# A change to a kernel

A Trainium2 kernel in raw Bass. Each change is traced through the code before it is run; then its result is given, and at the end why.

## The inputs

From the reference program:

~~~python
D_MODEL = 1024
BATCH = 1
SEQ = 1024
DEPTH = 1
DEC_BATCH = 8
DEC_SEQ = 1
PAST_LEN = 1024
PAGE_SIZE = 128
HEAD_DIM = 64
N_HEADS = 8
N_KV_HEADS = 2
GQA_GROUP = N_HEADS // N_KV_HEADS
WINDOW = 128
D_ATTN = N_HEADS * HEAD_DIM
D_KV = N_KV_HEADS * HEAD_DIM
D_LRU = 256
N_LRU_BLOCKS = 4
LRU_BLOCK = D_LRU // N_LRU_BLOCKS
LRU_CONV = 4
LRU_C = 8.0
D_SC = 256
SC_CONV = 3
D_MIX = D_ATTN + D_LRU + D_SC
D_IN = D_ATTN + 2 * D_KV + 2 * D_LRU + 3 * D_SC
D_FF = 2816
FFN_CONV = 3
EPS = 1e-6
kernel_name = "hymba_style_swa_rglru_shortconv_decoder_step"
_drawn_inputs = setup_inputs
def setup_inputs(seed: int = 0) -> dict:
    key = jax.random.key(seed)
    ks = jax.random.split(key, 32)
    nrm = jax.random.normal
    f32 = jnp.float32
    win = min(WINDOW, PAST_LEN)
    u = jax.random.uniform(ks[20], (DEPTH, D_LRU), f32, 0.9, 0.999)
    s = u ** (1.0 / LRU_C)
    lam = jnp.log(s) - jnp.log1p(-s)
    return {
        "x_prompt": nrm(ks[0], (BATCH, SEQ, D_MODEL), f32),
        "x_sample": nrm(ks[1], (DEC_BATCH, DEC_SEQ, D_MODEL), f32),
        "cache_k": nrm(ks[2], (DEPTH, DEC_BATCH, win, N_KV_HEADS, HEAD_DIM), f32),
        "cache_v": nrm(ks[3], (DEPTH, DEC_BATCH, win, N_KV_HEADS, HEAD_DIM), f32),
        "state_rglru": 0.5 * nrm(ks[4], (DEPTH, DEC_BATCH, D_LRU), f32),
        "state_lru_conv": 0.5 * nrm(ks[5], (DEPTH, DEC_BATCH, LRU_CONV - 1, D_LRU), f32),
        "state_sconv": 0.5 * nrm(ks[6], (DEPTH, DEC_BATCH, SC_CONV - 1, D_SC), f32),
        "state_ffn_conv": 0.5 * nrm(ks[7], (DEPTH, DEC_BATCH, FFN_CONV - 1, 2 * D_FF), f32),
        "g_mix": 1.0 + 0.02 * nrm(ks[8], (DEPTH, D_MODEL), f32),
        "w_in": nrm(ks[9], (DEPTH, D_MODEL, D_IN), f32) * D_MODEL ** -0.5,
        "sinks": 0.5 * nrm(ks[10], (DEPTH, N_HEADS), f32),
        "lru_conv_w": nrm(ks[11], (DEPTH, LRU_CONV, D_LRU), f32) * LRU_CONV ** -0.5,
        "lru_conv_b": 0.01 * nrm(ks[12], (DEPTH, D_LRU), f32),
        "lru_wa": nrm(ks[13], (DEPTH, N_LRU_BLOCKS, LRU_BLOCK, LRU_BLOCK), f32) * LRU_BLOCK ** -0.5,
        "lru_ba": 0.01 * nrm(ks[14], (DEPTH, D_LRU), f32),
        "lru_wi": nrm(ks[15], (DEPTH, N_LRU_BLOCKS, LRU_BLOCK, LRU_BLOCK), f32) * LRU_BLOCK ** -0.5,
        "lru_bi": 0.01 * nrm(ks[16], (DEPTH, D_LRU), f32),
        "lru_lambda": lam,
        "sc_conv_w": nrm(ks[17], (DEPTH, SC_CONV, D_SC), f32) * SC_CONV ** -0.5,
        "g_out": 1.0 + 0.02 * nrm(ks[18], (DEPTH, D_MIX), f32),
        "w_out": nrm(ks[19], (DEPTH, D_MIX, D_MODEL), f32) * D_MIX ** -0.5,
        "g_ffn": 1.0 + 0.02 * nrm(ks[21], (DEPTH, D_MODEL), f32),
        "w_up": nrm(ks[22], (DEPTH, D_MODEL, 2 * D_FF), f32) * D_MODEL ** -0.5,
        "ffn_conv_w": nrm(ks[23], (DEPTH, FFN_CONV, 2 * D_FF), f32) * FFN_CONV ** -0.5,
        "w_down": nrm(ks[24], (DEPTH, D_FF, D_MODEL), f32) * D_FF ** -0.5,
        "g_final": 1.0 + 0.02 * nrm(ks[25], (D_MODEL,), f32),
    }
def setup_inputs(seed=0):
    import zlib
    import numpy as np
    out = dict(_drawn_inputs(seed))
    spreads = {}
    factors = {'sinks': 8.0,
     'lru_ba': 8.0,
     'lru_bi': 8.0,
     'g_out': 29.919,
     'g_final': 21.907,
     'g_ffn': 7.19}
    for name, (base, spread) in spreads.items():
        noise = np.random.default_rng([zlib.crc32(name.encode()), seed]).standard_normal(out[name].shape)
        drawn = base * np.exp(spread * noise) if base else spread * noise
        out[name] = __import__('jax').numpy.asarray(drawn.astype(out[name].dtype))
    for name, factor in factors.items():
        out[name] = (out[name] * factor).astype(out[name].dtype)
    return out
~~~

## The kernel

This version passes the check below. Parts that the changes do not touch are left out, as marked.

~~~python
from contextlib import ExitStack
import numpy as np
import concourse.bass as bass
from concourse import mybir
F32 = mybir.dt.float32
F32R = mybir.dt.float32r
ALU = mybir.AluOpType
ACT = mybir.ActivationFunctionType
P = 128
D = 1024
KD = D // P
SEQ = 1024
NS = 8
T = SEQ + NS
NT = 3
TW = T // NT
LAST = TW - NS
HD = 64
G = 2
HG = 4
WIN = 128
NB = SEQ // WIN
FF = 2816
NF = FF // P
# ... lines 25 to 27 left out
MASKED = -1e30
C_LRU = 8.0
# ... lines 30 to 36 stand in the diff
LAST_SLOT0 = DOWN_SLOT0 + 2 * DOWNS
N_SLOTS = LAST_SLOT0 + 2
# ... lines 39 to 46 stand in the diff
Z_BLOCK = (0, 6, 7, 8, 9, 1, 2, 3, 4, 5, 10, 11, 13, 14, 12, 15)
FIRST_JOBS = tuple((s, t) for t in range(NT) for s in range(2))
FILL_JOB0 = NT * SC_SLOTS[0]
SB_JOB0 = NT * SB_SLOT0
X_SPLITS = NT * KD
OUT_JOB0 = NT * Z_SLOTS
UNITS = NB * G
FILLS = NT * 6 * KD // UNITS
FIRST_FILLS = 4
# ... lines 56 to 59 left out
FIN_GROUPS = [(t, g) for t in range(NT) for g in ((range(4), range(4, 8)) if t < NT - 1 else (range(4), range(4, 6), range(6, 7), range(7, 8)))]
FIN_POOL = KD - 2
FIN_ADDED = [(t, m) for t, g in FIN_GROUPS for m in g[1:]]
assert T % NT == 0 and TW % 2 == 0 and TW >= 256 and DOWN_SLOT0 % 4 == FFN_SLOT0 % 4 == 0
def pe_tasks():
    after, order = {}, []
    def put(place, name, reader):
        after.setdefault(place, []).append(name)
        order.append((name, reader))
# ... lines 69 to 83 left out
    put(OUT_JOB0, ("pv", UNITS - 2), "V")
    put(OUT_JOB0, ("norm", "A", 1), "A")
# ... lines 86 to 92 stand in the diff
SIDE = [name for name, _ in ORDER if name[0] == "sample" or name in (("norm", "A", 0), ("norm", "C", 0), ("norm", "A", 1))]
MAIN = [name for name, _ in ORDER if name not in SIDE]
SQ_STEPS = (("x", 0), ("x", 1), ("x", 2), ("B", 0), ("A", 0), ("C", 0), ("A", 1), ("C", 1), ("A", 2), ("C", 2))
def last_job(s):
    if s < 2:
        return FIRST_JOBS.index((s, NT - 1))
    if s < SB_SLOT0:
# ... lines 100 to 121 stand in the diff
    "p1": ("a11", "b11", "A", True), "p2": ("a12", "b21", "A", False),
    "p6": ("S2", "D2", "B", True), "p7": ("S3", "D3", "B", False), "p4": ("a22", "D4", "B", False),
    "p5": ("S1", "D1", "C", True), "p3": ("S4", "b22", "C", False),
# ... lines 125 to 152 stand in the diff
    return s + 1 if s < FFN_SLOT0 else s - 2 * NF + 1
def block_of(s):
# ... lines 155 to 161 stand in the diff
        return base + c if g == 0 else base + 4 + 6 * (g - 1) + (0, 1, 4, 5)[c]
    q = s - DOWN_SLOT0
# ... lines 164 to 185 left out
def build(nc, dram, outs):
    ctx = ExitStack()
    with ctx:
        def sb(name, shape, dt=F32):
            return ctx.enter_context(nc.sbuf_tensor(name, shape, dt))
        def sem(name):
            return ctx.enter_context(nc.semaphore(name))
        x_sb = sb("x_sb", [P, KD, T])
# ... lines 194 to 221 left out
        x2_sum = [att[:, o * TW:(o + 1) * TW] for o in (6, 0, 1)]
        x2_sq = [att[:, (7 + b) * TW:(8 + b) * TW] for b in range(2)]
# ... lines 224 to 278 left out
        PADC = SEQ + 2 + 3 * NS
        YC = PADC - 2
# ... lines 281 to 292 left out
        pad_g, tmp_g, tmp_u, y_g, y_u = scratch(PADC), scratch(YC), scratch(YC), scratch(T), scratch(T)
        pad_u = sb("pad_u", [P, PADC])[:, :]
        raw_view = [r[:, :] for r in raw] + [att[:, 3 * TW:3 * TW + KD * P]]
# ... lines 296 to 298 left out
        part_sum = [s_flat[:, i * HALF * P:(i + 1) * HALF * P] for i in range(len(SUMS))]
        stage = [s_flat[:, o:o + 2 * TW].rearrange("p (c t) -> p c t", c=2) for o in (0, 2 * TW)]
        act_d = nc.dram_tensor("act_d", [STORED, P, T], F32)
        x2_d = nc.dram_tensor("x2_d", [P, KD, T], F32)
        part_hi = {p: split_hi[e // 2][:, (e % 2) * HALF * P:(e % 2 + 1) * HALF * P] for e, p in enumerate(PART_HOME)}
        part_lo = {p: split_lo[e // 2][:, (e % 2) * HALF * P:(e % 2 + 1) * HALF * P] for e, p in enumerate(PART_HOME)}
        low, high = slice(0, HALF), slice(HALF, KD)
# ... lines 306 to 312 stand in the diff
            f"D{d + 2}": hx_lo[:, d * HALF:(d + 1) * HALF, :] for d in range(3)}
        x_f = {p: x_sb[:, k, t] for p, (k, t) in x_made.items()}
        psum = ctx.enter_context(nc.psum_tensor("psum", [P, 8 * 512], F32))
        job_ps = [psum[:, 512 * b:512 * b + TW] for b in range(3)]
        fin_ps = [psum[:, 512 * b:512 * b + TW] for b in FIN_BANK]
        bank = {c: psum[:, 512 * b:512 * b + TW] for c, b in BANK.items()}
# ... lines 319 to 325 left out
        raw_landed = [sem(f"raw_landed{r}") for r in range(RAW + 1)]
# ... lines 327 to 336 left out
        x2_sq_ready, x2_added = sem("x2_sq_ready"), sem("x2_added")
        x2_stored = [sem(f"x2_stored{t}") for t in range(NT)]
        x2_back = [sem(f"x2_back{t}") for t in range(NT)]
        x_part_made, x_hi_ready, x_ready = sem("x_part_made"), sem("x_hi_ready"), sem("x_ready")
        part_sum_ready, part_hi_ready, part_lo_ready = sem("part_sum_ready"), sem("part_hi_ready"), sem("part_lo_ready")
        product_done, read_by_act, read_by_dve = sem("product_done"), sem("read_by_act"), sem("read_by_dve")
        carried, state_out, tap_done, conv_done = sem("carried"), sem("state_out"), sem("tap_done"), sem("conv_done")
        w_hi_ready, w_lo_ready = sem("w_hi_ready"), sem("w_lo_ready")
        w0_landed, w0_hi_half, w0_lo_half = sem("w0_landed"), sem("w0_hi_half"), sem("w0_lo_half")
        h_hi_ready, h_ready = sem("h_hi_ready"), sem("h_ready")
        job_done, job_read = sem("job_done"), sem("job_read")
# ... lines 348 to 368 left out
        def tile(t):
            return slice(t * TW, (t + 1) * TW)
# ... lines 371 to 374 left out
        def f32(ap):
            return ap.bitcast(F32)
        block = ctx.enter_context(nc.Block())
        @block.sync
        def _(sp):
            w_dram = dram["w"]
            def load_slot(s):
                u, q = s - FFN_SLOT0, s - DOWN_SLOT0
                if RAW <= s < FFN_SLOT0 + RAW or q >= 4:
                    before = s - (RAW if s < DOWN_SLOT0 else 4)
                    sp.wait_ge(w_hi_ready, split_at(before))
                    sp.wait_ge(w_lo_ready, split_at(before))
# ... lines 387 to 393 stand in the diff
                sp.dma_start(act_d[n], act_f[0]).then_inc(act_stored, 16)
            def load_act(i):
# ... lines 396 to 402 stand in the diff
            for p in range(4):
                k = slice(2 * p, 2 * p + 2)
                if p < 2:
                    n = slice(p * KD * P // 2, (p + 1) * KD * P // 2)
                    sp.dma_start(raw[0][:, n], w_dram[Z_BLOCK[0]][:, n]).then_inc((w0_landed, raw_landed[0])[p], 16)
                sp.dma_start(x_sb[:, k, tile(0)], dram["x"][:, k, tile(0)]).then_inc(x0_landed[p], 16)
# ... lines 409 to 484 left out
        def _(pool):
# ... lines 486 to 498 left out
            def lo(s):
                pool.wait_ge(w_hi_ready, split_at(s))
                nc.gpsimd.tensor_tensor(split_lo[split_of(s)][:, :], raw_view[raw_of(s)],
                                        f32(split_hi[split_of(s)][:, :]), ALU.subtract).then_inc(w_lo_ready, 1)
            pool.wait_ge(h_ready, X_SPLITS)
            pool.wait_ge(w_lo_ready, 2)
# ... lines 505 to 508 left out
                                         base=0, pattern=[[1, WIN]], channel_multiplier=-1))
# ... lines 510 to 548 stand in the diff
                for c, pad in ((0, pad_g), (1, pad_u)):
                    if n:
                        pool.wait_ge(conv_done, 2 * (n - 1) + (2, 1)[c])
                        pool.wait_ge(state_out, 2 * (n - 1) + c + 1)
                    st = ffn_st[:, 16 * (2 * n + c):16 * (2 * n + c + 1)].rearrange("p (b k) -> p b k", b=NS)
                    nc.gpsimd.tensor_copy(samples(pad)[:, :, 0:2], st).then_inc(carried, 1)
                for c, pad in ((0, pad_g), (1, pad_u)):
                    pool.wait_ge(carried, 2 * n + c + 1)
                    pool.wait_ge(read_by_act, act_read(n, ("g", "u")[c]))
# ... lines 558 to 562 left out
            for t in range(NT - 1):
                ms = KD if t < NT - 2 else FIN_POOL
# ... lines 565 to 571 left out
        def _(act):
            link = Link(act, a_link)
            def hi(s):
                act.wait_ge(raw_landed[raw_of(s)], landed_at(s))
                q = s - DOWN_SLOT0
                before = split_before(s)
                if s < FFN_SLOT0 and before is not None:
                    act.wait_ge(job_done, last_job(before) + 1)
                elif 0 <= q < 4:
                    act.wait_ge(product_done, max(part_used(NF - 1, p) for p in PART_HOME[2 * q:2 * q + 2]))
                elif q >= 4:
                    act.wait_ge(half_done, before - DOWN_SLOT0 + 1)
                nc.scalar.activation(split_hi[split_of(s)][:, :], raw_view[raw_of(s)], ACT.Copy).then_inc(w_hi_ready, 1)
# ... lines 585 to 612 left out
            root(("norm", "x", 0), rstd[:, tile(0)], D)
# ... lines 614 to 616 left out
            root(("norm", "x", 1), rstd[:, tile(1)], D)
            root(("norm", "x", 2), rstd[:, tile(2)], D)
# ... lines 619 to 657 left out
                root(("norm", "B", t), rstd_b[:, tile(t)], 2 * P)
# ... lines 659 to 686 left out
            def square_c(t):
                act.wait_ge(job_read, SB_JOB0 + 2 * t + 2)
                if t:
                    act.wait_ge(task_done, done_at(("pv", UNITS - 1)))
                    act.wait_ge(task_done, done_at(("norm", "C", t - 1)))
                square(zb[:, 8:10, tile(t)], sq_c if t else sq_c0)
            def merged_c(t):
                act.wait_ge(cm_ready, t + 1)
                for k in range(2):
# ... lines 696 to 724 stand in the diff
                else:
                    block, half_ = divmod(("a11", "a12", "a21", "a22").index(name), 2)
                    s = FFN_SLOT0 + 2 * n + block
                    act.wait_ge(raw_landed[raw_of(s)], landed_at(s))
                    src = raw_view[raw_of(s)][:, half_ * HALF * P:(half_ + 1) * HALF * P]
                nc.scalar.activation(part_hi[name], src, ACT.Copy).then_inc(part_hi_ready, 1)
# ... lines 731 to 756 left out
            hi(OUT_SLOT0 + 2)
            root(("norm", "A", 1), rstd_a[1], HG * P)
# ... lines 759 to 766 stand in the diff
                if o == 4:
# ... lines 768 to 780 left out
                if o == 12:
                    root(("norm", "X", 0), rstd[:, tile(0)], D)
                if o == 17:
# ... lines 784 to 810 stand in the diff
                    act.wait_ge(conv_done, 2 * (n - 1) + (2, 1)[c])
                    act.wait_ge(state_out, 2 * (n - 1) + c + 1)
                pad, src = (pad_g, pad_u)[c], bank["EF"[c]]
                nc.scalar.activation(pad[:, 2 + 2 * TW:2 + SEQ], src[:, 0:LAST], ACT.Copy)
# ... lines 815 to 821 stand in the diff
                k = 3 * (2 * n + c)
                nc.scalar.activation((tmp_g, tmp_u)[c], (pad_g, pad_u)[c][:, 0:YC], ACT.Copy,
                                     scale=ffn_cw[:, k:k + 1]).then_inc(tap_done, 1)
            def silu(n):
                act.wait_ge(conv_done, 2 * n + 2)
                nc.scalar.activation(y_g, y_g, ACT.Silu).then_inc(silu_done, 1)
            def split_act(i):
                e = ENTRIES[i % len(ENTRIES)]
                act.wait_ge(act_landed[i % 2], 16 * (i // 2 + 1))
                if i < len(ENTRIES):
                    act.wait_ge(product_done, product_at(NF - 1, "p1" if i < 2 else "p2"))
                else:
                    act.wait_ge(half_done, 2 * (i - len(ENTRIES)) + 2)
# ... lines 835 to 858 stand in the diff
                    part(n + 1, "a11")
# ... lines 860 to 924 left out
        def _(dve):
# ... lines 926 to 936 left out
            def w_lo_ffn(s):
                dve.wait_ge(w_hi_ready, split_at(s))
                V.tensor_tensor(split_lo[split_of(s)][:, :], raw_view[raw_of(s)], f32(split_hi[split_of(s)][:, :]),
                                ALU.subtract).then_inc(w_lo_ready, 1)
# ... lines 941 to 971 left out
            reciprocal(("norm", "x", 0), rstd[:, tile(0)])
# ... lines 973 to 978 left out
            reciprocal(("norm", "x", 1), rstd[:, tile(1)])
            evac(2, k_sb)
            evac(3, x_pad[:, 3:])
            reciprocal(("norm", "x", 2), rstd[:, tile(2)])
# ... lines 983 to 1131 left out
                    reciprocal(("norm", "B", j - 28), rstd_b[:, tile(j - 28)])
# ... lines 1133 to 1210 left out
            def c_lo(t):
                dve.wait_ge(cm_ready, t + 1)
                dve.wait_ge(h_hi_ready, X_SPLITS + 2 * t + 2)
                for k in range(2):
                    ins = V.tensor_tensor(h_lo[:, 6 + k, tile(t)], c_out[k][:, tile(t)],
# ... lines 1216 to 1227 stand in the diff
                for k in ks:
                    ins = V.scalar_tensor_tensor(out=x_sb[:, k, tile(t)], in0=x_sb[:, k, tile(t)], scalar=gain_ffn[:, k:k + 1],
                                                 in1=rstd[:, tile(t)], op0=ALU.mult, op1=ALU.mult)
                ins.then_inc(x_part_made, 1)
            def x_diff(name, a, b, op):
                dve.wait_ge(x_part_made, X_MADE.index(name))
                V.tensor_tensor(x_f[name], x_f[a], x_f[b], op).then_inc(x_part_made, 1)
            def x_part_lo(name):
# ... lines 1236 to 1242 stand in the diff
                                ALU.add).then_inc(job_read, 1)
            for i in range(UNITS):
# ... lines 1245 to 1248 left out
                    reciprocal(("norm", "B", NT - 1), rstd_b[:, tile(NT - 1)])
# ... lines 1250 to 1284 left out
            sq_tree("A", 1, HG, sq_a01)
            w_lo_ffn(OUT_SLOT0 + 1)
# ... lines 1287 to 1303 stand in the diff
                if o < 2:
                    att_evac(UNITS - 2 + o)
# ... lines 1306 to 1334 left out
                    reciprocal(("norm", "X", 0), rstd[:, tile(0)])
                if o == 13:
# ... lines 1337 to 1361 stand in the diff
            def part_add(n, name):
                a, b = {"S1": ("a21", "a22"), "S2": ("a11", "S1"), "S3": ("a11", "a21"), "S4": ("a12", "S2")}[name]
                if name == "S1":
                    for s in (FFN_SLOT0 + 2 * n, FFN_SLOT0 + 2 * n + 1):
                        dve.wait_ge(raw_landed[raw_of(s)], landed_at(s))
                if b in SUMS:
                    dve.wait_ge(part_sum_ready, sum_at(n, b))
                right = part_sum[SUMS.index(b)] if b in SUMS else raw_part(n, b)
                V.tensor_tensor(part_sum[SUMS.index(name)], raw_part(n, a), right, ALU.add).then_inc(part_sum_ready, 1)
            def part_rest(n, name):
                dve.wait_ge(part_hi_ready, part_at(n, name))
                whole = part_sum[SUMS.index(name)] if name in SUMS else raw_part(n, name)
                V.tensor_tensor(part_lo[name], whole, f32(part_hi[name]), ALU.subtract).then_inc(part_lo_ready, 1)
            def read_v2(n):
                dve.wait_ge(product_done, product_at(n, "p6"))
                dve.wait_ge(read_by_act, act_read(n, "V1"))
                V.tensor_tensor(v2, v1, bank["B"], ALU.subtract).then_inc(read_by_dve, 1)
            def read_v3(n):
                dve.wait_ge(product_done, product_at(n, "p7"))
                V.tensor_tensor(v3, bank["B"], v1, ALU.subtract).then_inc(read_by_dve, 1)
            def read_c22(n):
                dve.wait_ge(product_done, product_at(n, "p5"))
                dve.wait_ge(read_by_dve, dve_read(n, "V3"))
                V.tensor_tensor(pad_u[:, 2 + TW:2 + 2 * TW], v3, bank["C"], ALU.subtract).then_inc(read_by_dve, 1)
            def read_c21(n):
                dve.wait_ge(product_done, product_at(n, "p4"))
                V.tensor_tensor(pad_u[:, 2:2 + TW], bank["B"], v1, ALU.subtract).then_inc(read_by_dve, 1)
            def read_c12(n):
                dve.wait_ge(product_done, product_at(n, "p3"))
                dve.wait_ge(read_by_dve, dve_read(n, "V2"))
                V.tensor_tensor(pad_g[:, 2 + TW:2 + 2 * TW], bank["C"], v2, ALU.add).then_inc(read_by_dve, 1)
            def tap_1(n, c):
                dve.wait_ge(tap_done, 2 * n + (2, 1)[c])
                pad, tmp, k = (pad_g, pad_u)[c], (tmp_g, tmp_u)[c], 3 * (2 * n + c) + 1
                link(V.scalar_tensor_tensor(out=tmp, in0=pad[:, 1:1 + YC], scalar=ffn_cw[:, k:k + 1], in1=tmp,
                                            op0=ALU.mult, op1=ALU.add))
            def tap_2(n, c):
                pad, tmp, y, k = (pad_g, pad_u)[c], (tmp_g, tmp_u)[c], (y_g, y_u)[c], 3 * (2 * n + c) + 2
# ... lines 1400 to 1410 left out
            def act_rest(i):
                e = ENTRIES[i % len(ENTRIES)]
                dve.wait_ge(act_hi_ready, i + 1)
                V.tensor_tensor(h_lo[:, e:e + 2, tile(0)], stage[i % 2], f32(h_hi[:, e:e + 2, tile(0)]), ALU.subtract).then_inc(act_split, 1)
            def last_rest(c):
                dve.wait_ge(last_hi_ready, c + 1)
                V.tensor_tensor(h_lo[:, 4 + c, :], act_f[c], f32(h_hi[:, 4 + c, :]), ALU.subtract).then_inc(last_split, 1)
            def down_evac(n):
                t, m = divmod(n % (NT * KD), KD)
                dve.wait_ge(down_done, n + 1)
                if n < NT * KD:
# ... lines 1422 to 1452 stand in the diff
                    part_add(n + 1, "S1")
                    part_rest(n + 1, "a11")
# ... lines 1455 to 1530 left out
        def _(pe):
# ... lines 1532 to 1594 left out
            def task(name):
                same = SIDE if name in SIDE else MAIN
                n = same.index(name)
                if n:
                    before = same[n - 1]
                    if name == ("pv", 0):
                        pe.wait_ge(read_v, read_at(("sample", 0)))
                    pe.wait_ge(read_a if ORDER[TASK[before]][1] == "A" else read_v, read_at(before))
                out_ps = side_ps if name in SIDE else task_ps
                kind = name[0]
                if kind == "norm":
                    _, which, t = name
                    if which == "X":
                        pe.wait_ge(x2_added, (KD - 1) * (t + 1))
                        total = x2_sum[t]
                    else:
                        pe.wait_ge(sq_sum_ready, SQ_STEPS.index((which, 0 if which == "B" else t)) + 1)
                        total = {"x": sq_x[t][:, 0, :], "B": sq_b[:, 0, tile(t)], "A": (sq_a if t > 1 else sq_a01)[:, 0, :],
                                 "C": (sq_c if t else sq_c0)[:, 0, :]}[which]
                    ins = mm(out_ps[:, 0:TW], ones[:, :], total, start=True, stop=True)
                if kind == "v":
                    for b in range(4):
                        n = 4 * name[1] + b
                        ins = nc.tensor.transpose(task_ps[:, b * P:(b + 1) * P], vT[:, n * WIN:(n + 1) * WIN], ident[:, :])
                if kind == "pv":
                    u = name[1]
                    n = u // 2
                    pe.wait_ge(probs_t_ready, u + 1)
                    blocks = [1] if n == 0 else [0, 1]
                    for b in blocks:
                        for g in range(G):
                            ins = mm(task_ps[g * HD:(g + 1) * HD, 0:2 * WIN], v_tok[:, n - 1 + b, g * HD:(g + 1) * HD],
                                     probs_t[:, b, 2 * g * WIN:2 * (g + 1) * WIN], start=(b == blocks[0]), stop=(b == 1))
                if kind == "sample":
                    sample(name[1]).then_inc(task_done, 1)
                    return
                ins.then_inc(task_done, 1)
# ... lines 1632 to 1686 left out
            for i in range(UNITS):
# ... lines 1688 to 1692 left out
                lo = FIRST_FILLS if i == 0 or early else 0
# ... lines 1694 to 1702 left out
                for name in AFTER.get(("late", i), []):
# ... lines 1704 to 1710 stand in the diff
                if j == 2:
                    pe.wait_ge(read_a, read_at(("norm", "A", 1)))
                if m == 0:
                    pe.wait_ge(h_ready, X_SPLITS + 2 * t + 1)
# ... lines 1715 to 1717 left out
                for k in range(KD):
                    if m == 0 and k == 6:
                        pe.wait_ge(h_ready, X_SPLITS + 2 * t + 2)
                    wh, wl = wslot(s, k)
                    xh, xl = xs(k)
# ... lines 1723 to 1725 left out
                ins.then_inc(job_done, 1)
                for name in AFTER.get(J, []):
# ... lines 1728 to 1746 stand in the diff
                    for p, (a, b) in enumerate(((wh, xh), (wh, xl), (wl, xh))):
                        ins = mm(bank[to], a, b, start=(fresh and k == p == 0),
                                 stop=(k == HALF - 1 and p == 2), skip_group_check=True)
                ins.then_inc(product_done, 1)
            def down_pair(i):
# ... lines 1752 to 1754 left out
                for m in range(KD):
# ... lines 1756 to 1765 left out
                    for kk in range(2):
                        wh, wl = wslot(s, kk * 4 + m % 4)
                        xh, xl = h_hi[:, e + kk, tile(0)], h_lo[:, e + kk, tile(0)]
# ... lines 1769 to 1773 left out
                        ins.then_inc(down_done, 1)
# ... lines 1775 to 1786 stand in the diff
                t, m = divmod(n, KD)
                g = fin_group(t, m)
                ms = FIN_GROUPS[g][1]
                if m != ms[-1]:
                    return
                if len(ms) > 1:
                    pe.wait_ge(fin_added, FIN_ADDED.index((t, m)) + 1)
# ... lines 1794 to 1828 left out
    cols = np.arange(2048)
# ... lines 1830 to 1883 left out
~~~

## The check

Each version is built for the chip and then run in the instruction-level simulator with its race detector on. The run must end, and the outputs must be finite and agree with the reference within bounds. A version can fail by a data race, a semaphore race, a deadlock, NaN or inf, wrong values, a read of memory that it has not written, or a refusal by the build. The simulator fills memory that was never written with NaN and refuses most reads of bytes that still belong to an earlier tile.

## Change 1, to the kernel above

~~~diff
--- before.py
+++ after.py
@@ -30,7 +30,8 @@
 RAW, SPLIT = 3, 2
 Z_SLOTS = 16
 OUT_SLOT0 = Z_SLOTS
-FFN_SLOT0 = OUT_SLOT0 + NT * KD
+OUT_SLOTS = 2 * KD
+FFN_SLOT0 = OUT_SLOT0 + OUT_SLOTS
 DOWN_PAIRS = NG - 1
 DOWNS = NT * DOWN_PAIRS
 DOWN_SLOT0 = FFN_SLOT0 + 2 * NF
@@ -39,8 +40,8 @@
 DOWN_BANK = (1, 2, 7, 3, 6, 4, 0, 5)
 FIN_BANK = (3, 6, 4, 5)
 FIN_FREE = (4, 5, 6, 8)
-POOL_SLOT0 = OUT_SLOT0 + 12
 HALF = KD // 2
+SPLIT_OUT = {1: 4, 2: 5, 3: 6, 4: 7, 9: 8, 10: 9, 11: 10, 12: 11, 17: 12, 18: 13, 19: 14, 20: 15}
 ENTRIES = (0, 2, 6)
 STORED = 2 * DOWN_PAIRS
 K_SLOT, LX_SLOTS, LG_SLOTS, V_SLOT, Q_SLOT0, SC_SLOTS, SU_SLOTS, SB_SLOT0 = 0, (1, 3), (2, 4), 5, 6, (10, 12), (11, 13), 14
@@ -86,7 +87,7 @@
     put(OUT_JOB0 + 1, ("pv", UNITS - 1), "V")
     for o, name in ((3, "C1"), (5, "A2"), (8, "C2"), (11, "X0"), (16, "X1")):
         put(OUT_JOB0 + o, ("norm", name[0], int(name[1])), "A")
-    put(("first", "p1"), ("norm", "X", 2), "A")
+    put(("first", "c12"), ("norm", "X", 2), "A")
     return after, order
 AFTER, ORDER = pe_tasks()
 TASK = {name: n for n, (name, _) in enumerate(ORDER)}
@@ -100,22 +101,28 @@
         return NT * (s + 1) - 1
     if s < Z_SLOTS:
         return OUT_JOB0 - 2 + s - SB_SLOT0
-    return OUT_JOB0 + s - OUT_SLOT0
+    return OUT_JOB0 + max(o for o in range(NT * KD) if out_slot(o) == s)
+def out_block(o):
+    t, i = divmod(o, KD)
+    return KD - 1 - i if t == 1 else i
+def out_slot(o):
+    t, i = divmod(o, KD)
+    return OUT_SLOT0 + (i, KD - 1 - i if i < HALF else KD + i - HALF, 3 * HALF - 1 - i if i < HALF else KD + i)[t]
 def split_of(s):
     if s in (SPLIT, SPLIT + 1):
         return s
     if s in (SB_SLOT0, SB_SLOT0 + 1):
         return 2 + s - SB_SLOT0
-    if OUT_SLOT0 <= s < FFN_SLOT0 - 4:
-        return (1, 0, 2, 3)[(s - OUT_SLOT0) % 4]
-    if FFN_SLOT0 - 4 <= s < FFN_SLOT0:
-        return (s - OUT_SLOT0) % 4
+    if OUT_SLOT0 <= s < FFN_SLOT0:
+        return (1, 0, 2, 3, 1, 0, 2, 3, 3, 2, 0, 1, 1, 0, 2, 3)[s - OUT_SLOT0]
     if s >= FFN_SLOT0:
         return s % 4
     return s % SPLIT
 def split_before(s):
     return max((r for r in range(s) if split_of(r) == split_of(s)), default=None)
 PARTS = ("a11", "S2", "a12", "S3", "S1", "a21", "a22", "S4")
+FIRST_PARTS = ("a12", "a11", "a21", "a22")
+SECOND_PARTS = ("S2", "S3", "S1", "S4", "a11", "a12", "a21", "a22")
 PART_HOME = ("a11", "S2", "a12", "S3", "S1", "a21", "a22", "S4")
 SUMS = ("S1", "S2", "S3", "S4")
 PRODUCTS = {
@@ -125,28 +132,41 @@
     "g1": ("a11", "t2a", "E", True), "g2": ("a12", "t2b", "E", False),
     "u1": ("a21", "t2a", "F", True), "u2": ("a22", "t2b", "F", False),
 }
-BANK = {"A": 3, "B": 4, "C": 5, "E": 6, "F": 0}
-FIRST_ORDER = ("p1", "p6", "p5", "p2", "p7", "p4", "g1", "g2", "u1", "u2", "p3")
+FIRST_PRODUCTS = {
+    "c12": (("a11", "b12"), ("a12", "b22"), "C"), "c22": (("a21", "b12"), ("a22", "b22"), "D"),
+    "c11": (("a11", "b11"), ("a12", "b21"), "A"), "c21": (("a21", "b11"), ("a22", "b21"), "B"),
+    "g2": (("a11", "t2a"), ("a12", "t2b"), "E"), "u2": (("a21", "t2a"), ("a22", "t2b"), "F"),
+}
+BANK = {"A": 3, "B": 4, "C": 5, "D": 1, "E": 6, "F": 0}
+FIRST_ORDER = ("c12", "c22", "c11", "c21", "g2", "u2")
 UP_ORDER = ("p1", "g1", "p6", "p2", "g2", "p7", "p5", "u1", "p4", "u2", "p3")
-FIRST_PARTS = ("a11", "S2", "S1", "a12", "S3", "a22", "a21", "S4")
-X_PARTS = ("b11", "b21", "b22", "D1", "D2", "D3", "D4", "t2a", "t2b")
-X_MADE = ("b11", "b21", "b12", "D1", "b22", "D3", "D2", "D4", "t2a", "t2b")
+X_PARTS = ("b11", "b21", "b12", "b22", "D2", "D3", "t2a", "t2b", "D4", "D1")
+X_MADE = ("b11", "b21", "b12", "b22", "D1", "D3", "D2", "D4", "t2a", "t2b")
+FIRST_READS = ("c22", "c21", "c12", "c11", "g", "u")
 ACT_READS = ("V1", "c11", "g", "u")
 DVE_READS = ("V2", "V3", "c22", "c21", "c12")
 def product_at(n, name):
-    return len(UP_ORDER) * n + (UP_ORDER if n else FIRST_ORDER).index(name) + 1
+    if n == 0:
+        return FIRST_ORDER.index(name) + 1
+    return len(FIRST_ORDER) + len(UP_ORDER) * (n - 1) + UP_ORDER.index(name) + 1
+def parts_by(n):
+    return len(FIRST_PARTS) + len(PARTS) * n
 def part_at(n, name):
-    return len(PARTS) * n + (PARTS if n else FIRST_PARTS).index(name) + 1
+    if n == 0:
+        return FIRST_PARTS.index(name) + 1
+    return parts_by(n - 1) + (SECOND_PARTS if n == 1 else PARTS).index(name) + 1
 def part_used(n, name):
+    if n == 0:
+        return max((product_at(0, p) for p, (*pairs, _) in FIRST_PRODUCTS.items() if name in dict(pairs)), default=0)
     return max(product_at(n, p) for p, (part, _, _, _) in PRODUCTS.items() if part == name)
 def act_read(n, name):
-    return len(ACT_READS) * n + ACT_READS.index(name) + 1
+    return FIRST_READS.index(name) + 1 if n == 0 else len(FIRST_READS) + len(ACT_READS) * (n - 1) + ACT_READS.index(name) + 1
 def dve_read(n, name):
-    return len(DVE_READS) * n + DVE_READS.index(name) + 1
+    return len(DVE_READS) * (n - 1) + DVE_READS.index(name) + 1
 def sum_at(n, name):
-    return len(SUMS) * n + SUMS.index(name) + 1
+    return len(SUMS) * (n - 1) + SUMS.index(name) + 1
 def raw_of(s):
-    return s % RAW if s < FFN_SLOT0 else (1, 2, 0, 3)[(s - FFN_SLOT0) % 4]
+    return s % RAW if s < FFN_SLOT0 else (FFN_SLOT0 % RAW, (FFN_SLOT0 + 1) % RAW, (FFN_SLOT0 + 2) % RAW, RAW)[(s - FFN_SLOT0) % 4]
 def landed_at(s):
     return 16 * sum(raw_of(r) == raw_of(s) for r in range(s + 1))
 def split_at(s):
@@ -155,7 +175,7 @@
     if s < OUT_SLOT0:
         return Z_BLOCK[s]
     if s < FFN_SLOT0:
-        return Z_SLOTS + (s - OUT_SLOT0) % KD
+        return Z_SLOTS + next(out_block(o) for o in range(NT * KD) if out_slot(o) == s)
     base = Z_SLOTS + KD
     if s < DOWN_SLOT0:
         g, c = divmod(s - FFN_SLOT0, 4)
@@ -306,7 +326,7 @@
         t0, t1, t2 = (slice(t * TW, (t + 1) * TW) for t in range(NT))
         x_made = {"b11": (low, t0), "b21": (high, t0), "b12": (low, t1), "b22": (high, t1), "t2a": (low, t2), "t2b": (high, t2),
                   "D1": (low, t0), "D2": (high, t1), "D3": (low, t1), "D4": (high, t0)}
-        x_home = {"b11": (low, t0), "b21": (high, t0), "b22": (high, t1), "D1": (low, t1), "t2a": (low, t2), "t2b": (high, t2)}
+        x_home = {"b11": (low, t0), "b21": (high, t0), "b22": (high, t1), "b12": (low, t1), "D1": (low, t1), "t2a": (low, t2), "t2b": (high, t2)}
         x_hi = {p: h_hi[:, k, t] for p, (k, t) in x_home.items()} | {
             f"D{d + 2}": hx_hi[:, d * HALF:(d + 1) * HALF, :] for d in range(3)}
         x_lo = {p: h_lo[:, k, t] for p, (k, t) in x_home.items()} | {
@@ -387,7 +407,7 @@
                 elif u == RAW:
                     sp.wait_ge(task_done, done_at(("norm", "C", 2)))
                 elif u >= 4:
-                    sp.wait_ge(part_lo_ready, len(PARTS) * (u // 2 - 1))
+                    sp.wait_ge(part_lo_ready, parts_by(u // 2 - 2))
                 sp.dma_start(raw_view[raw_of(s)], w_dram[block_of(s)]).then_inc(raw_landed[raw_of(s)], 16)
             def store_act(n):
                 sp.wait_ge(act_ready, n + 1)
@@ -396,7 +416,7 @@
                 t, g = divmod(i, DOWN_PAIRS)
                 sp.wait_ge(act_stored, 16 * (2 * g + 2))
                 if i < 2:
-                    sp.wait_ge(part_lo_ready, len(PARTS) * NF)
+                    sp.wait_ge(part_lo_ready, parts_by(NF - 1))
                 else:
                     sp.wait_ge(act_split, i - 1)
                 sp.dma_start(stage[i % 2], act_d[2 * g:2 * g + 2, :, t * TW:(t + 1) * TW].rearrange("c p t -> p c t")).then_inc(act_landed[i % 2], 16)
@@ -510,39 +530,6 @@
             nc.gpsimd.affine_select(out=mask[:, WIN:], in_=mask[:, WIN:], compare_op=ALU.is_ge, fill=MASKED,
                                     base=0, pattern=[[-1, WIN]], channel_multiplier=1).then_inc(consts_made, 1)
             nc.gpsimd.memset(gate_w, 0.0).then_inc(gate_zeroed, 1)
-            for m in range(1, KD):
-                pool.wait_ge(x2_sq_ready, m + 1)
-                if m > 1:
-                    pool.wait_ge(x2_added, m - 1)
-                nc.gpsimd.tensor_tensor(x2_sum[0], x2_sum[0], x2_sq[m % 2], ALU.add).then_inc(x2_added, 1)
-            pool.wait_ge(w_lo_ready, POOL_SLOT0)
-            for s in range(POOL_SLOT0, FFN_SLOT0):
-                lo(s)
-            def raw_part(name):
-                block, half_ = divmod(("a11", "a12", "a21", "a22").index(name), 2)
-                return raw_view[raw_of(FFN_SLOT0 + block)][:, half_ * HALF * P:(half_ + 1) * HALF * P]
-            def first_sum(name, a, b):
-                nc.gpsimd.tensor_tensor(part_sum[SUMS.index(name)], a, b, ALU.add).then_inc(part_sum_ready, 1)
-                pool.wait_ge(part_sum_ready, sum_at(0, name))
-            def first_lo(name):
-                pool.wait_ge(part_hi_ready, part_at(0, name))
-                whole = part_sum[SUMS.index(name)] if name in SUMS else raw_part(name)
-                nc.gpsimd.tensor_tensor(part_lo[name], whole, f32(part_hi[name]), ALU.subtract).then_inc(part_lo_ready, 1)
-            for s in (FFN_SLOT0, FFN_SLOT0 + 1):
-                pool.wait_ge(raw_landed[raw_of(s)], landed_at(s))
-            pool.wait_ge(h_ready, X_SPLITS + 2 * NT)
-            first_sum("S1", raw_part("a21"), raw_part("a22"))
-            first_sum("S2", raw_part("a11"), part_sum[0])
-            first_lo("a11")
-            first_lo("S2")
-            first_sum("S3", raw_part("a11"), raw_part("a21"))
-            first_lo("S1")
-            first_lo("a12")
-            first_sum("S4", raw_part("a12"), part_sum[1])
-            first_lo("S3")
-            first_lo("a22")
-            first_lo("a21")
-            first_lo("S4")
             pool.wait_ge(state_landed, 16)
             pool.wait_ge(x_ready, len(X_PARTS))
             for n in range(NF):
@@ -696,29 +683,33 @@
                     ins = nc.scalar.activation(h_hi[:, 6 + k, tile(t)], c_out[k][:, tile(t)], ACT.Copy)
                 ins.then_inc(h_hi_ready, 1)
             def x2_square(j):
-                t, m = divmod(j, KD)
+                t, i = divmod(j, KD)
+                m = out_block(j)
                 act.wait_ge(job_read, OUT_JOB0 + j + 1)
-                if m > 2:
-                    act.wait_ge(x2_added, (KD - 1) * t + m - 2)
-                elif m and t:
+                if i > 2:
+                    act.wait_ge(x2_added, (KD - 1) * t + i - 2)
+                elif i and t:
                     act.wait_ge(x2_added, (KD - 1) * t)
-                nc.scalar.activation(x2_sq[m % 2] if m else x2_sum[t], x_sb[:, m, tile(t)], ACT.Square).then_inc(x2_sq_ready, 1)
-                if m % 2:
-                    act.dma_start(x2_d[:, m - 1:m + 1, tile(t)], x_sb[:, m - 1:m + 1, tile(t)]).then_inc(x2_stored[t], 16)
+                nc.scalar.activation(x2_sq[i % 2] if i else x2_sum[t], x_sb[:, m, tile(t)], ACT.Square).then_inc(x2_sq_ready, 1)
+                if i % 2:
+                    ms = slice(m // 2 * 2, m // 2 * 2 + 2)
+                    act.dma_start(x2_d[:, ms, tile(t)], x_sb[:, ms, tile(t)]).then_inc(x2_stored[t], 16)
             def x_part_hi(name):
                 act.wait_ge(x_part_made, X_MADE.index(name) + 1)
                 if name in ("b11", "b21"):
                     act.wait_ge(job_done, OUT_JOB0 + KD)
-                elif name in ("b22", "D1"):
+                elif name in ("b12", "b22"):
                     act.wait_ge(job_done, OUT_JOB0 + 2 * KD)
+                elif name == "D1":
+                    act.wait_ge(product_done, product_at(0, "c22"))
                 elif name in ("t2a", "t2b"):
                     act.wait_ge(job_done, OUT_JOB0 + 3 * KD)
                 nc.scalar.activation(x_hi[name], x_f[name], ACT.Copy).then_inc(x_hi_ready, 1)
             def part(n, name):
-                if n:
+                if n == 0 or n == 1 and name in SUMS:
+                    act.wait_ge(job_done, last_job(split_before(FFN_SLOT0 + PART_HOME.index(name) // 2)) + 1)
+                else:
                     act.wait_ge(product_done, part_used(n - 1, name))
-                else:
-                    act.wait_ge(job_done, OUT_JOB0 + NT * KD - 4 + PART_HOME.index(name) // 2 + 1)
                 if name in SUMS:
                     act.wait_ge(part_sum_ready, sum_at(n, name))
                     src = part_sum[SUMS.index(name)]
@@ -759,8 +750,8 @@
             probs_t_copy(UNITS - 1)
             hi(OUT_SLOT0 + 3)
             for o in range(NT * KD):
-                if o and o <= NT * KD - 4:
-                    hi(OUT_SLOT0 + o + 3)
+                if o in SPLIT_OUT:
+                    hi(OUT_SLOT0 + SPLIT_OUT[o])
                 if o == 2:
                     square_c(1)
                     merged_ab(1)
@@ -784,27 +775,29 @@
                     root(("norm", "X", 1), rstd[:, tile(1)], D)
                 for j in SQ_AT.get(o, ()):
                     x2_square(j)
-                for name in {14: ("b11",), 15: ("b21",), 19: ("b22", "D1"), 20: ("D2",), 21: ("D3",), 22: ("D4",)}.get(o, ()):
+                for name in {14: ("b11",), 15: ("b21",), 18: ("b12", "b22"), 21: ("D2",), 22: ("D3",)}.get(o, ()):
                     x_part_hi(name)
-                for name in {21: ("a11",), 22: ("S2",), 23: ("S1", "a12", "S3")}.get(o, ()):
+                for name in {21: ("a12",), 22: ("a11",), 23: ("a21",)}.get(o, ()):
                     part(0, name)
             x2_square(NT * KD - 1)
-            for name in FIRST_PARTS[5:]:
-                part(0, name)
+            part(0, "a22")
             def samples(pad):
                 return pad[:, SEQ + 2:SEQ + 2 + 3 * NS].rearrange("p (b k) -> p b k", b=NS)
             def read_v1(n):
                 act.wait_ge(product_done, product_at(n, "p1"))
-                if n:
+                if n > 1:
                     act.wait_ge(read_by_dve, dve_read(n - 1, "c21"))
                 nc.scalar.activation(v1, bank["A"], ACT.Copy).then_inc(read_by_act, 1)
             def read_c11(n):
                 act.wait_ge(product_done, product_at(n, "p2"))
-                if n:
-                    act.wait_ge(conv_done, 2 * n)
-                else:
+                act.wait_ge(conv_done, 2 * n)
+                nc.scalar.activation(pad_g[:, 2:2 + TW], bank["A"], ACT.Copy).then_inc(read_by_act, 1)
+            def read_first(name):
+                act.wait_ge(product_done, product_at(0, name))
+                if name in ("c11", "c12"):
                     act.wait_ge(x_ready, len(X_PARTS))
-                nc.scalar.activation(pad_g[:, 2:2 + TW], bank["A"], ACT.Copy).then_inc(read_by_act, 1)
+                pad, t = (pad_g, pad_u)[name[1] == "2"], int(name[2]) - 1
+                nc.scalar.activation(pad[:, 2 + t * TW:2 + (t + 1) * TW], bank[FIRST_PRODUCTS[name][2]], ACT.Copy).then_inc(read_by_act, 1)
             def read_rest(n, c):
                 act.wait_ge(product_done, product_at(n, ("g2", "u2")[c]))
                 if n:
@@ -815,7 +808,8 @@
                 nc.scalar.activation(samples(pad)[:, :, 2], src[:, LAST:], ACT.Copy).then_inc(read_by_act, 1)
             def tap(n, c):
                 act.wait_ge(carried, 2 * n + c + 1)
-                act.wait_ge(read_by_dve, dve_read(n, ("c12", "c21")[c]))
+                if n:
+                    act.wait_ge(read_by_dve, dve_read(n, ("c12", "c21")[c]))
                 act.wait_ge(read_by_act, act_read(n, ("g", "u")[c]))
                 if n:
                     act.wait_ge(conv_done, 2 * (n - 1) + (2, 1)[c])
@@ -835,24 +829,28 @@
                 nc.scalar.activation(h_hi[:, e:e + 2, tile(0)], stage[i % 2], ACT.Copy).then_inc(act_hi_ready, 1)
             def split_last(c):
                 act.wait_ge(act_ready, STORED + c + 1)
-                act.wait_ge(product_done, len(UP_ORDER) * NF)
+                act.wait_ge(product_done, product_at(NF - 1, UP_ORDER[-1]))
                 nc.scalar.activation(h_hi[:, 4 + c, :], act_f[c], ACT.Copy).then_inc(last_hi_ready, 1)
-            read_v1(0)
             root(("norm", "X", 2), rstd[:, tile(2)], D)
+            read_first("c22")
             x_part_hi("t2a")
             x_part_hi("t2b")
-            read_c11(0)
-            part(1, "a11")
-            part(1, "S2")
+            x_part_hi("D4")
+            x_part_hi("D1")
+            read_first("c21")
+            for name in SECOND_PARTS[0:4]:
+                part(1, name)
+            read_first("c12")
+            read_first("c11")
+            for name in SECOND_PARTS[4:6]:
+                part(1, name)
             read_rest(0, 0)
-            for name in ("a12", "S3", "S1", "a21"):
-                part(1, name)
             read_rest(0, 1)
-            part(1, "a22")
             tap(0, 1)
             for n in range(1, NF):
                 more = n < NF - 1
-                part(n, "S4")
+                for name in SECOND_PARTS[6:] if n == 1 else PARTS[7:]:
+                    part(n, name)
                 tap(n - 1, 0)
                 read_v1(n)
                 if more:
@@ -1216,12 +1214,13 @@
                                           f32(h_hi[:, 6 + k, tile(t)]), ALU.subtract)
                 ins.then_inc(h_ready, 1)
             def x2_add(j):
-                t, m = divmod(j, KD)
-                if m == 0:
+                t, i = divmod(j, KD)
+                if i == 0:
                     return
                 dve.wait_ge(x2_sq_ready, j + 1)
-                dve.wait_ge(x2_added, (KD - 1) * t + m - 1)
-                V.tensor_tensor(x2_sum[t], x2_sum[t], x2_sq[m % 2], ALU.add).then_inc(x2_added, 1)
+                if j > 1:
+                    dve.wait_ge(x2_added, (KD - 1) * t + i - 1)
+                V.tensor_tensor(x2_sum[t], x2_sum[t], x2_sq[i % 2], ALU.add).then_inc(x2_added, 1)
             def x_norm(t, name):
                 ks = range(HALF) if name in ("b11", "b12", "t2a") else range(HALF, KD)
                 dve.wait_ge(x2_stored[t], 16 * HALF)
@@ -1236,7 +1235,7 @@
                 dve.wait_ge(x_hi_ready, X_PARTS.index(name) + 1)
                 V.tensor_tensor(x_lo[name], x_f[name], f32(x_hi[name]), ALU.subtract).then_inc(x_ready, 1)
             def out_evac(j):
-                t, m = divmod(j, KD)
+                t, m = j // KD, out_block(j)
                 dve.wait_ge(job_done, OUT_JOB0 + j + 1)
                 dve.wait_ge(x_back[m], 16)
                 V.tensor_tensor(x_sb[:, m, tile(t)], job_ps[(OUT_JOB0 + j) % 3], x_sb[:, m, tile(t)],
@@ -1287,17 +1286,14 @@
             for o in range(NT * KD):
                 if o == 0:
                     w_lo_ffn(OUT_SLOT0 + 2)
-                elif OUT_SLOT0 + o + 3 < POOL_SLOT0:
-                    w_lo_ffn(OUT_SLOT0 + o + 3)
+                elif o in SPLIT_OUT:
+                    w_lo_ffn(OUT_SLOT0 + SPLIT_OUT[o])
                 for j in SQ_AT.get(o, ()):
-                    if j >= KD:
-                        x2_add(j)
+                    x2_add(j)
                 if o == 17:
                     x_norm(1, "b12")
                 if o == 18:
-                    x_norm(1, "b22")
-                if o == 19:
-                    x_part_lo("b22")
+                    x_part_lo("b12")
                 if o == 2:
                     sq_tree("C", 1, 2, sq_c)
                 out_evac(o)
@@ -1337,25 +1333,22 @@
                     x_norm(0, "b11")
                 if o == 14:
                     x_norm(0, "b21")
+                if o == 15:
                     x_part_lo("b11")
-                if o == 15:
                     x_part_lo("b21")
                 if o == 16:
                     reciprocal(("norm", "X", 1), rstd[:, tile(1)])
                 if o == 17:
+                    x_norm(1, "b22")
+                if o == 18:
+                    x_part_lo("b22")
+                if o == 19:
                     x_diff("D1", "b11", "b12", ALU.subtract)
-                if o == 18:
+                if o == 20:
                     x_diff("D3", "b12", "b22", ALU.subtract)
-                if o == 19:
                     x_diff("D2", "b22", "D1", ALU.add)
-                    x_part_lo("D1")
-                if o == 20:
+                if o == 21:
                     x_diff("D4", "b21", "D2", ALU.subtract)
-                    x_part_lo("D2")
-                if o == 21:
-                    x_part_lo("D3")
-                if o == 22:
-                    x_part_lo("D4")
             def raw_part(n, name):
                 block, half_ = divmod(("a11", "a12", "a21", "a22").index(name), 2)
                 return raw_view[raw_of(FFN_SLOT0 + 2 * n + block)][:, half_ * HALF * P:(half_ + 1) * HALF * P]
@@ -1422,31 +1415,37 @@
                     dve.wait_ge(x2_back[t], 16)
                 src = down_ps[m] if n < NT * KD else fin_ps[n % 4]
                 V.tensor_tensor(x_sb[:, m, tile(t)], src, x_sb[:, m, tile(t)], ALU.add).then_inc(down_read, 1)
+            for name in FIRST_PARTS[0:3]:
+                part_rest(0, name)
             x2_add(NT * KD - 1)
+            part_rest(0, "a22")
             V.memset(pad_u[:, 0:2], 0.0)
-            read_v2(0)
+            x_part_lo("D2")
+            x_part_lo("D3")
             reciprocal(("norm", "X", 2), rstd[:, tile(2)])
             x_norm(2, "t2a")
-            read_v3(0)
+            x_norm(2, "t2b")
             x_part_lo("t2a")
-            x_norm(2, "t2b")
-            read_c22(0)
             x_part_lo("t2b")
+            x_part_lo("D4")
+            x_part_lo("D1")
+            for name in SUMS:
+                part_add(1, name)
+            for name in SECOND_PARTS[0:4]:
+                part_rest(1, name)
+            dve.wait_ge(x_ready, len(X_PARTS))
             V.memset(pad_g[:, 0:2], 0.0)
-            read_c21(0)
-            dve.wait_ge(part_lo_ready, len(PARTS))
-            for name in ("S1", "S2", "S3", "S4"):
-                part_add(1, name)
-            for name in ("a11", "S2", "a12", "S3", "S1", "a21"):
+            for name in SECOND_PARTS[4:6]:
                 part_rest(1, name)
             for n in range(1, NF):
                 more = n < NF - 1
-                read_c12(n - 1)
+                if n > 1:
+                    read_c12(n - 1)
                 tap_1(n - 1, 1)
-                part_rest(n, "a22")
+                part_rest(n, "a21" if n == 1 else "a22")
                 tap_2(n - 1, 1)
                 tap_1(n - 1, 0)
-                part_rest(n, "S4")
+                part_rest(n, "a22" if n == 1 else "S4")
                 tap_2(n - 1, 0)
                 read_v2(n)
                 if more:
@@ -1704,7 +1703,7 @@
                     task(name)
             for j in range(NT * KD):
                 t, m = divmod(j, KD)
-                s = OUT_SLOT0 + j
+                s = out_slot(j)
                 J = OUT_JOB0 + j
                 pe.wait_ge(w_lo_ready, s + 1)
                 pe.wait_ge(job_read, J - 1 if j < 2 else J - 2)
@@ -1728,19 +1727,33 @@
                     task(name)
                 if j == 0:
                     transposes(UNITS - 1)
+            def first_product(name):
+                *pairs, to = FIRST_PRODUCTS[name]
+                for c, (part, x) in enumerate(pairs):
+                    pe.wait_ge(part_lo_ready, part_at(0, part))
+                    pe.wait_ge(x_ready, X_PARTS.index(x) + 1)
+                    for k in range(HALF):
+                        cols = slice(k * P, (k + 1) * P)
+                        wh, wl, xh, xl = part_hi[part][:, cols], part_lo[part][:, cols], x_hi[x][:, k, :], x_lo[x][:, k, :]
+                        for p, (a, b) in enumerate(((wh, xh), (wh, xl), (wl, xh))):
+                            ins = mm(bank[to], a, b, start=(c == k == p == 0), stop=(c == 1 and k == HALF - 1 and p == 2))
+                ins.then_inc(product_done, 1)
             def product(n, name):
                 part, x, to, fresh = PRODUCTS[name]
                 pe.wait_ge(part_lo_ready, part_at(n, part))
-                if n == 0:
-                    pe.wait_ge(x_ready, X_PARTS.index(x) + 1)
+                pe.wait_ge(x_ready, len(X_PARTS))
                 if name == "p2":
                     pe.wait_ge(read_by_act, act_read(n, "V1"))
                 if name in ("p7", "p4", "p3"):
                     pe.wait_ge(read_by_dve, dve_read(n, {"p7": "V2", "p4": "V3", "p3": "c22"}[name]))
-                if n and name in ("p1", "g1", "u1"):
+                if name in ("p1", "g1", "u1"):
                     pe.wait_ge(read_by_act, act_read(n - 1, {"p1": "c11", "g1": "g", "u1": "u"}[name]))
-                if n and name in ("p6", "p5"):
-                    pe.wait_ge(read_by_dve, dve_read(n - 1, {"p6": "c21", "p5": "c12"}[name]))
+                if name in ("p6", "p5"):
+                    before = {"p6": "c21", "p5": "c12"}[name]
+                    if n == 1:
+                        pe.wait_ge(read_by_act, act_read(0, before))
+                    else:
+                        pe.wait_ge(read_by_dve, dve_read(n - 1, before))
                 for k in range(HALF):
                     cols = slice(k * P, (k + 1) * P)
                     wh, wl, xh, xl = part_hi[part][:, cols], part_lo[part][:, cols], x_hi[x][:, k, :], x_lo[x][:, k, :]
@@ -1775,12 +1788,13 @@
                     elif m % 4 == 3:
                         ins.then_inc(half_done, 1)
             pe.wait_ge(job_read, OUT_JOB0 + NT * KD)
-            for n in range(NF):
-                for name in UP_ORDER if n else FIRST_ORDER:
+            for name in FIRST_ORDER:
+                first_product(name)
+                for name_ in AFTER.get(("first", name), []):
+                    task(name_)
+            for n in range(1, NF):
+                for name in UP_ORDER:
                     product(n, name)
-                    if n == 0:
-                        for name_ in AFTER.get(("first", name), []):
-                            task(name_)
             for i in range(DOWNS):
                 down_pair(i)
             def fin_sum(n):
~~~

### Trace

1. Hunks in order.
- Constants: out projection drops to 16 weight slots, `FFN_SLOT0` = 32, and `SPLIT_OUT` appears.
- Norm X 2 moves after first product "c12".
- `out_block`, `out_slot`, `last_job`, `split_of`: slot reuse over three tiles, reversed block order in tile 1.
- `FIRST_PARTS`, `SECOND_PARTS`, `FIRST_PRODUCTS`, bank D = 1, `X_PARTS`, `X_MADE`, and the count functions from `product_at` to `sum_at`.
- `block_of`, `x_home` (adds b12), SP waits through `parts_by`.
- Pool loses its x2 adds, its loop of `lo` calls from `POOL_SLOT0` on and its first sums.
- Act: `x2_square`, `x_part_hi`, `part`, `read_first`, `tap`, the tail.
- DVE: x2 adds for tile 0, new loop steps, new tail.
- PE: `out_slot(j)`, `first_product`, `product` for n >= 1 only.

2. Slots. t=0 gives 0..7. t=1 gives 7,6,5,4,8,9,10,11 with blocks 7,6,5,4,3,2,1,0. t=2 gives 11,10,9,8,12..15 with blocks 0..7. Slot 8 holds block 3 for both o=12 and o=19, and slot 11 holds block 0 for o=15 and o=16. `block_of` takes the first o that matches, and the two users agree.

3. Does a split overwrite a live buffer? Slot 8 uses buffer 3 after slot 7, whose last job is o=8; it is split at o=9. Slots 9, 10, 11 follow slots 6, 5, 4 (last jobs 9, 10, 11), split at 10, 11, 12. Slots 12..15 follow 11, 10, 9, 8 (last jobs 16..19), split at 17..20 and used at 20..23. `act.wait_ge(job_done, last_job(before) + 1)` closes each, without a cycle: the awaited job always precedes the split's step.

4. Raw buffers. `raw_of(32..35)` = 2, 0, 1, 3, and the waits on slots 29, 30, 31 name raw 2, 0, 1. At u=4 the wait is `parts_by(0)` = 4, all parts of n=0. At u=46 it is `parts_by(21)` = 172, the final total. Consistent.

5. x2 work. For t=1, i=1, m=6, so `ms` is 6:8, exactly the blocks of i=0 and i=1. Four stores per tile give 64, as `x_norm` waits. Square i reuses `x2_sq[i % 2]` after count 7t+i-2, which is the add of i-2. The add waits 7t+i-1; j=1 needs only `x2_sq_ready` >= 2, which covers the sum's first write. `SQ_AT` is left out, so whether DVE's tile-0 adds can block against Act's early steps is not visible. Root X 0 at o=12 precedes the squares of that step and needs tile 0's sum, so those squares come earlier.

6. X parts. Made order: b11 (13), b21 (14), b12 and b22 (17), D1 (19), D3 and D2 (20), D4 (21), t2a, t2b: equals `X_MADE`. Act's hi order is b11, b21, b12, b22, D2, D3, t2a, t2b, D4, D1, and DVE's lo order is the same: equals `X_PARTS`. D1 overwrites b11 after its lo at 15, D3 overwrites b12 after its lo at 18, D2 overwrites b22 after its lo at 18. D1's split home is b12's; b12 is used by c12 and c22 only, and Act waits `product_at(0, "c22")` = 2. Closed.

7. Weight parts. a12 goes to buffer 1 after job o=20, a11 to buffer 0 after 21, a21 to buffer 2 after 22, a22 to buffer 3 after 23. For n=1 the S parts wait for those jobs, since no first product reads an S part. a11 and a12 wait 5, a21 and a22 wait 6, the last first products that read them. The lo order a12, a11, a21, a22, then S2, S3, S1, S4, a11, a12, a21, a22 matches `part_at`.

8. First products and banks. c12 in C=5, c22 in D=1, c11 in A=3, c21 in B=4, g2 in E=6, u2 in F=0. PE has waited for all `job_read`, so banks 0 and 1 are free. Act reads c22, c21, c12, c11, g, u, the order of `FIRST_READS`. At n=1, p1 waits 4, p6 waits 2, p5 waits 3, g1 waits 5, u1 waits 6: each names that bank's reader. Could Act and DVE block each other after the loop? DVE's part_rest of a12, a11, a21 needs Act's steps 21..23, x2_add(23) needs the square before part a22, and c22 then needs a22's lo. No cycle shows.

9. Moved pad heads. DVE writes `V.memset(pad_u[:, 0:2], 0.0)`; Act's `tap(0, 1)` reads `pad_u[:, 0:YC]`, including columns 0 and 1. The old `read_by_dve` wait is now under `if n:`. Does anything replace it? The memset precedes DVE's D2..D1 lo instructions, which raise `x_ready`; Act waits `x_ready` 10 in `read_first("c12")` before tap. Ordered through a later DVE completion.

10. The same question for pad_g. DVE: `dve.wait_ge(x_ready, len(X_PARTS))`, then `V.memset(pad_g[:, 0:2], 0.0)`, with no increment, then part_rest(1, a11) and (1, a12), which raise `part_lo_ready`. Act's `tap(0, 0)` reads `pad_g[:, 0:YC]`. Its waits at n=0 are `carried` >= 1 and `read_by_act` >= 5; both the `read_by_dve` and `conv_done` waits are skipped. In the old code `dve_read(0, "c12")` came after this memset on DVE and ordered it.

11. Indirect paths into `tap(0, 0)`. `carried` comes from Pool, whose last waits before it are `state_landed` and `x_ready` 10, and all ten x_ready increments precede the memset. `read_by_act` is Act's own. Act's preceding part(1, a21) and part(1, a22) wait `product_done` 6 and `raw_landed`. Products 1 to 6 need `part_lo_ready` up to 4 and `x_ready` up to 8, all before the memset. Slots 34 and 35 wait for out slot 31's split and for norm C 2. `read_rest(0, 0)` waits product 5 only. Act's earlier S1..S4 parts wait `part_sum_ready`, raised by part_add before the memset. No Act wait reaches a DVE instruction at or after the memset of pad_g.

12. The tap instruction, its waits and the DVE tail are all printed. The engines are independent and order only through semaphores, as the Trainium skill's architecture overview says, so the write and read of pad_g columns 0 and 1 are unordered. In likely timing the memset lands first and values would be right, but no semaphore says so.

13. Forecast: the slot reuse, counts and products hold, so values should be right if the memset wins. The certain fault is the missing order between DVE's pad_g memset and Act's `tap(0, 0)`, which the race detector should report. Hidden `SQ_AT` leaves a smaller deadlock possibility. A data race is expected first.

Verdict before the run: it fails with a data race (chance of passing: 10 in 100).

### Result

The version failed with a data race.

~~~text
RaceCondition: Single-core race (core 0)
READ(x_sb) without proper synchronization with prior op WRITE(x_sb) which is DVE instruction #644, but this READ is only synchronized with DVE instructions through #639.
Prior Instruction I-4144 : DVE Memset wait:S[x_ready]>=10 out=[dt.float32@x_sb_set:[[8256, 128], [1, 2]]] mode=Const constant=0 
Current Instruction I-1572 : ACT Activation wait:S[read_by_act]>=5 out=[dt.float32@x_sb_set+1050:[[8256, 128], [1, 1048]]] in=[dt.float32@x_sb_set:[[8256, 128], [1, 1048]], 0, dt.float32@const_set+160:[[292, 128], [1, 1]], 0] func=ActivationFunctionType.Copy  update:S[tap_done]++1
~~~

## Trying a fix

Steps 10 and 11 found it: I-4144 is `V.memset(pad_g[:, 0:2], 0.0)`, DVE #644, and I-1572 is `tap(0, 0)`, waiting `read_by_act` 5. Coverage through #639 fits S4's `part_add`. The memset belongs before the sums, whose `part_sum_ready` Act awaits.

~~~diff
--- before.py
+++ after.py
@@ -1430,10 +1430,10 @@
             x_part_lo("D4")
             x_part_lo("D1")
+            dve.wait_ge(x_ready, len(X_PARTS))
+            V.memset(pad_g[:, 0:2], 0.0)
             for name in SUMS:
                 part_add(1, name)
             for name in SECOND_PARTS[0:4]:
                 part_rest(1, name)
-            dve.wait_ge(x_ready, len(X_PARTS))
-            V.memset(pad_g[:, 0:2], 0.0)
             for name in SECOND_PARTS[4:6]:
                 part_rest(1, name)
~~~

Act waits `part_sum_ready` up to 4 in its S parts before `tap(0, 0)`, and each of those increments now follows the memset on DVE. The wait for ten `x_ready` counts still protects the x parts under pad_g, and D1 needs nothing from the sums, so no cycle arises. No count changes. The remaining risk is a later fault in left-out lines, such as state stores or `SQ_AT`, that this race hid. Chance of passing: 83 in 100.

The patched version passed the check.

The run confirms that the race is gone and that no later fault shows; the patched version was not run on a chip. The patch cures the fault. The four sums now stand behind the wait for `x_ready` 10, which the memset needs and they do not. Another cure, not run, is in `tap` at n=0, with a wait for `part_lo_ready` at `part_at(1, "a11")`, since `part_rest(1, "a11")` follows the memset on DVE.

## Why change 1 failed

The rule comes from the message: a READ must be synchronized with the prior WRITE. The architecture page agrees that engines meet only through semaphores. In the kernel before change 1, `dve_read(0, "c12")` was reached by `read_c12(0)`, behind the memset on DVE.

On a chip the values could be wrong: if the memset is late, the tap reads old `x_sb` data in the convolution's two zero columns. Not run; timing probably favours the memset.

The trace in hindsight. The forecast was right, and for the real cause. Steps 10 and 11 decided it.

Step 5 left `SQ_AT` open because its lines are left out. The patched version keeps that code and passed, so the deadlock named in step 13 as a smaller possibility does not occur in the simulator. Step 9's closure of the `pad_u` memset rests on later DVE increments of `x_ready`; the patched version leaves that memset where it was, and the check accepts it. The remark that the memset likely lands first is a guess about timing; no run on a chip shows it.

To carry over. When a change puts an existing wait under `if n:`, list every write that wait ordered besides the one it names. A memset without an increment that only that wait ordered needs another semaphore path to the first-trip reader; the increment of a later compute instruction on the same engine, awaited by the reader, is such a path.
